# One transformer-style layer: adaptive norms, gated recurrences and a convolutional feed-forward

A Trainium2 kernel in Tile, and a series of changes to it. Each change is traced through the code, then its result is given.

The kernel turns the work into a list of `steps`, each with weight names and a matmul function, and a `side` table of callbacks that run just before a step. Weights arrive by SP DMA into three `raw` buffers, and `w_split` turns each into a high and a low part for three-pass matmuls. Steps 0 to 7 run in a block where all engines keep code order; afterwards only Activation and SP keep it, and Tile orders the rest by the reads and writes it traces. Most working tiles share one tag `s` with 60 slots, and matmul results rotate through eight PSUM banks. `load_rest` loads further constants and computes `lb_sb`, `omlb` and `wrx`, while `table` places the activation-table loads by hand.

## The inputs

The reference program's inputs, by name, type and shape:

~~~text
x: float32 [1, 2048, 1024]
c: float32 [1, 1024]
ln1_g: float32 [1, 1024]
ln2_g: float32 [1, 1024]
w_ada: float32 [1, 1024, 6144]
b_ada: float32 [1, 6144]
w_in: float32 [1, 1024, 3600]
lb_params: float32 [1, 512]
w_gk: float32 [1, 16, 256]
b_gk: float32 [1, 256]
gn_a: float32 [1, 128]
gn_b: float32 [1, 128]
w_out: float32 [1, 1024, 1024]
w_up: float32 [1, 1024, 5632]
conv_w: float32 [1, 3, 5632]
conv_b: float32 [1, 5632]
w_down: float32 [1, 2816, 1024]
lnf_g: float32 [1024]
~~~

## The kernel

This version passes the check below. Parts that the changes do not touch are left out, as marked.

~~~python
from collections import defaultdict
from contextlib import ExitStack
import concourse.bass as bass
import concourse.tile as tile
from concourse import mybir
from concourse.masks import make_identity
from concourse._compat import with_exitstack
F32 = mybir.dt.float32
F32R = mybir.dt.float32r
U8 = mybir.dt.uint8
AF = mybir.ActivationFunctionType
ALU = mybir.AluOpType
AX = mybir.AxisListType
ENG = mybir.EngineType
P = 128
S = 2048
D = 1024
KD = D // P
DFF = 2816
NF = DFF // P
T = 512
NT = T // P
NSUB = S // T
CH = 64
HC = CH // 2
EPS = 1e-6
TINY = 2.0 ** -63
SET_SIGMOID, SET_LNEXP, SET_SILU = 2, 6, 18
DOWN_CHUNKS = [(0, 1), (2, 3), (4, 5), (6, 7), (8,), (9,), (10,)]
UP_BEFORE = [5, 9, 13, 17, 19, 22, 22]
def in_names():
    n = [f"f{h}" for h in range(4)]
    n += [f"ga{i}" for i in range(4)]
    n += ["q0"] + [f"ia{i}" for i in range(4)] + ["q1", "q2", "q3"]
    n += ["kb0", "qb0", "kb1", "qb1"]
    n += [f"vb{i}" for i in range(4)]
    n += [f"gb{i}" for i in range(4)]
    return n
def weight_names():
    n = in_names()
    n += [f"o{dh}{kp}" for dh in range(2) for kp in range(4)]
    for f in range(NF):
        n += [f"ua{f}", f"uv{f}"]
    for ch in DOWN_CHUNKS:
        for dh in range(2):
            n += [f"d{dh}_{kp}" for kp in ch]
    return n
@with_exitstack
def kernel_body(
    ctx: ExitStack,
    tc: tile.TileContext,
    x: bass.AP,
    c: bass.AP,
    g1: bass.AP,
    g2: bass.AP,
    w_ada1: bass.AP,
    b_ada1: bass.AP,
    w_ada: bass.AP,
    b_ada: bass.AP,
    ws: bass.AP,
    wt: bass.AP,
    wr: bass.AP,
    lbp: bass.AP,
    wgk: bass.AP,
    bgk: bass.AP,
    gna: bass.AP,
    gnb: bass.AP,
    cw: bass.AP,
    cb: bass.AP,
    lnf: bass.AP,
    out: bass.AP,
):
    nc = tc.nc
    act, vec, pool, pe, sp = nc.scalar, nc.vector, nc.gpsimd, nc.tensor, nc.sync
    WIDX = {n: i for i, n in enumerate(weight_names())}
    const = ctx.enter_context(tc.tile_pool(name="const", bufs=1))
    rawp = ctx.enter_context(tc.tile_pool(name="rawp", bufs=3))
    wsp = ctx.enter_context(tc.tile_pool(name="wsp", bufs=4))
    slots = ctx.enter_context(tc.tile_pool(name="slots", bufs=60))
    xp = ctx.enter_context(tc.tile_pool(name="xp", bufs=8))
    small = ctx.enter_context(tc.tile_pool(name="small", bufs=3))
    psp = ctx.enter_context(tc.tile_pool(name="psp", bufs=8, space=bass.MemoryType.PSUM))
    ctx.enter_context(
        tc.manual_schedule(engines={ENG.Activation, ENG.SP})
    )
    def slot(dt=F32):
        return slots.tile([P, T], dt, tag="s", name="s")
    def bank():
        return psp.tile([P, T], F32, tag="ps", name="ps")
    def tiny(n, tag):
        return small.tile([P, n], F32, tag=tag, name=tag)
    def table(i):
        act.add_instruction(
            mybir.InstLoadActFuncSet(
                name=nc.get_next_instruction_name(),
                act_func_set_id=i,
                engine=ENG.Activation,
            )
        )
    def split_into(hi, lo, src, hi_engine=None, lo_engine=None):
        if hi_engine is None:
            act.copy(hi, src)
        else:
            hi_engine.tensor_copy(hi, src)
        (lo_engine or vec).tensor_tensor(lo, src, hi.bitcast(F32), op=ALU.subtract)
    def cons(shape, name, dt=F32):
        return const.tile(shape, dt, name=name)
    ident = cons([P, P], "ident")
    c_sb = cons([P, KD], "c_sb")
    g1_sb = cons([P, KD], "g1_sb")
    g2_sb = cons([P, KD], "g2_sb")
    lb_sb = cons([P, 4], "lb_sb")
    omlb = cons([P, 4], "omlb")
    wgk_sb = cons([P, 256], "wgk_sb")
    bgk_sb = cons([P, 2], "bgk_sb")
    gna_sb = cons([P, P], "gna_sb")
    gnb_sb = cons([P, P], "gnb_sb")
    cw_sb = cons([P, 2 * NF, 3], "cw_sb")
    cb_sb = cons([P, 2 * NF], "cb_sb")
    wrx = cons([P, KD, P], "wrx", F32R)
    ones = cons([P, P], "ones")
    resets = cons([P, T], "resets")
    mask = cons([P, P], "mask", U8)
    maskf = slots.tile([P, P], F32, tag="s", name="maskf")
    halo = cons([P, 2 * NF, 2], "halo")
    St = [cons([P, P], f"St{i}") for i in range(6)]
    gain = [cons([P, KD], f"gain{i}") for i in range(2)]
    shift2 = cons([P, KD], "shift2")
    gt = [cons([P, D], f"gt{i}") for i in range(2)]
    b1_sb = cons([P, KD, 2], "b1_sb")
    m1_sb = cons([P, KD, 2], "m1_sb")
    sp.dma_start(c_sb, c)
    sp.dma_start(g1_sb, g1)
    sp.dma_start(b1_sb.rearrange("p k m -> p (k m)"), b_ada1)
    make_identity(nc, ident)
    pool.memset(ones, 1.0)
    pool.memset(resets, 1.0)
    pool.memset(resets.rearrange("p (c t) -> p c t", t=CH)[:, :, 0:1], 0.0)
    pool.memset(maskf, 1.0)
    pool.affine_select(
        out=maskf,
        in_=maskf,
        compare_op=ALU.is_ge,
        fill=0.0,
        base=0,
        pattern=[[1, P]],
        channel_multiplier=-1,
    )
    vec.tensor_copy(mask, maskf)
    pool.memset(halo, 0.0)
    for t_ in St:
        pool.memset(t_, 0.0)
    pool.memset(wgk_sb, 0.0)
    def load_rest():
        sp.dma_start(g2_sb, g2)
        sp.dma_start(lb_sb, lbp)
        sp.dma_start(wgk_sb[0:16], wgk)
        sp.dma_start(wgk_sb[32:48], wgk)
        sp.dma_start(bgk_sb, bgk)
        sp.dma_start(gna_sb, gna)
        sp.dma_start(gnb_sb, gnb)
        sp.dma_start(cw_sb.rearrange("p a b -> p (a b)"), cw)
        sp.dma_start(cb_sb, cb)
        wr_raw = slot()
        sp.dma_start(wr_raw[:, 0:P], wr)
        act.mul(wrx.rearrange("p k m -> p (k m)"), ones[:, 0:1].broadcast_to([P, D]), 0.0)
        wv = wr_raw[:, 0:P].rearrange("p (k r) -> p k r", r=16)
        split_into(wrx[:, :, 0:16], wrx[:, :, 32:48], wv)
        mx, e_, sm = tiny(4, "lba"), tiny(4, "lbb"), tiny(4, "lbc")
        vec.tensor_tensor(mx, lb_sb, lb_sb, op=ALU.max)
        vec.tensor_tensor(mx, lb_sb, mx, op=ALU.subtract)
        act.activation(e_, mx, AF.Exp)
        vec.reciprocal(sm, e_)
        vec.tensor_tensor(sm, e_, sm, op=ALU.mult)
        vec.tensor_tensor(lb_sb, sm, sm, op=ALU.subtract)
        vec.tensor_scalar(omlb, lb_sb, -1.0, 1.0, op0=ALU.mult, op1=ALU.add)
    ada_acc = {}
    def ada_start(j):
        ada_acc[j] = []
        for hh in range(2):
            acc = slot()
            pool.memset(acc, 0.0)
            sp.dma_start(acc[0:1, :], b_ada[j - 2 : j - 1, hh * T : (hh + 1) * T])
            ada_acc[j].append(acc)
    ada_raw = {}
    def ada_load(j, k):
        ada_raw[j, k] = []
        for hh in range(2):
            raw = slot()
            sp.dma_start(raw, w_ada[k * P : (k + 1) * P, (j - 2) * D + hh * T : (j - 2) * D + (hh + 1) * T])
            ada_raw[j, k].append(raw)
    def ada_tile(j, k):
        for acc, raw in zip(ada_acc[j], ada_raw.pop((j, k))):
            vec.scalar_tensor_tensor(acc, raw, c_sb[:, k : k + 1], acc, op0=ALU.mult, op1=ALU.add)
    def ada_columns(j):
        acc = ada_acc.pop(j)
        pt = bank()
        for k in range(KD):
            pe.matmul(
                pt[:, k : k + 1], lhsT=acc[k // 4][:, (k % 4) * P : (k % 4 + 1) * P], rhs=ones[:, 0:1], start=True, stop=True
            )
        return pt
    def ada_rows(j, dst):
        acc = ada_acc.pop(j)
        for dh in range(2):
            pt = bank()
            pe.matmul(pt, lhsT=ones, rhs=acc[dh], start=True, stop=True)
            act.copy(dst[:, dh * T : (dh + 1) * T], pt)
    def ada_norm2():
        pt = ada_columns(4)
        vec.scalar_tensor_tensor(gain[1], pt[:, 0:KD], 1.0, g2_sb, op0=ALU.add, op1=ALU.mult)
        pt = ada_columns(3)
        vec.tensor_copy(shift2, pt[:, 0:KD])
    ada1_raw = {}
    def ada1_load(k):
        ada1_raw[k] = []
        for n in range(4):
            raw = slot()
            sp.dma_start(raw, w_ada1[k, n])
            ada1_raw[k].append(raw)
    ada1_acc = {}
    def ada1_sum(k, n):
        raw = ada1_raw[k][n]
        if n == 0:
            ada1_acc[k] = slot()[:, 0 : 2 * P]
        acc = ada1_acc[k]
        for m in range(2):
            src, cs = raw[:, m * 2 * P : (m + 1) * 2 * P], c_sb[:, 2 * n + m : 2 * n + m + 1]
            if n == 0 and m == 0:
                vec.tensor_scalar(acc, src, cs, None, op0=ALU.mult)
            else:
                vec.scalar_tensor_tensor(acc, src, cs, acc, op0=ALU.mult, op1=ALU.add)
        if n == 3:
            del ada1_raw[k]
    def ada1_end(k):
        acc = ada1_acc.pop(k)
        pt = bank()
        for m in range(2):
            pe.matmul(
                pt[:, m : m + 1], lhsT=acc[:, m * P : (m + 1) * P], rhs=ones[:, 0:1], start=True, stop=True
            )
        vec.tensor_tensor(m1_sb[:, k], pt[:, 0:2], b1_sb[:, k], op=ALU.add)
        vec.scalar_tensor_tensor(
            gain[0][:, k : k + 1], m1_sb[:, k, 0:1], 1.0, g1_sb[:, k : k + 1], op0=ALU.add, op1=ALU.mult
        )
    def rstd_start(parts, n):
        v = tiny(n, f"rv{n}")
        r = tiny(n, f"rr{n}")
        vec.scalar_tensor_tensor(v, parts[:, 0], EPS, parts[:, 1], op0=ALU.add, op1=ALU.add)
        act.activation(r, v, AF.Ln)
        act.activation(r, r, AF.Exp, scale=-0.5)
        return v, r
    def rstd_end(v, r, n):
        t_ = tiny(n, f"rt{n}")
        vec.tensor_tensor(t_, r, r, op=ALU.mult)
        vec.tensor_tensor(t_, t_, v, op=ALU.mult)
        vec.tensor_scalar(t_, t_, -0.5, 1.5, op0=ALU.mult, op1=ALU.add)
        vec.tensor_tensor(r, r, t_, op=ALU.mult)
        return r
    def square_mean(src, dst, n):
        junk = slot()
        act.activation(junk[:, 0 : src.shape[-1]], src, AF.Square, scale=float(n) ** -0.5, accum_out=dst)
    steps = []
    side = defaultdict(list)
    def add(names, mm, kind="early"):
        steps.append((names, mm, kind))
        return len(steps) - 1
    def at(i, fn):
        side[i].append(fn)
    def split_passes(a, b):
        return ((a[0], b[0]), (a[0], b[1]), (a[1], b[0]))
    def feature_mm(h, dst):
        def mm(w):
            pt = bank()
            n = 0
            for k in range(KD):
                for wv, hv in split_passes(w[0], h[k]):
                    pe.matmul(
                        pt, lhsT=wv[:, k * P : (k + 1) * P], rhs=hv, start=(n == 0), stop=(n == 3 * KD - 1)
                    )
                    n += 1
            dst.append(pt)
        return mm
    def token_mm(lhs, i, n, banks):
        def mm(w):
            if i == 0:
                banks.extend(bank() for _ in range(NT))
            for tt in range(NT):
                for k2 in range(2):
                    k = 2 * i + k2
                    ps = split_passes(lhs[k], w[0])
                    for m, (hv, wv) in enumerate(ps):
                        pe.matmul(
                            banks[tt],
                            lhsT=hv[:, tt * P : (tt + 1) * P],
                            rhs=wv[:, k2 * T : (k2 + 1) * T],
                            start=(i == 0 and k2 == 0 and m == 0),
                            stop=(i == n - 1 and k2 == 1 and m == 2),
                        )
        return mm
    def norm_T(xn, sg, dst, k):
        norm_end(norm_turn(xn, k), sg, dst, k, vec)
    def norm_turn(xn, k):
        pt = bank()
        for tt in range(NT):
            src = xn[tt][k // 4][:, (k % 4) * P : (k % 4 + 1) * P]
            pe.transpose(pt[:, tt * P : (tt + 1) * P], src, ident)
        return pt
    def norm_end(pt, sg, dst, k, hi_engine, between=None):
        hf = slot()
        shift = m1_sb[:, k, 1:2] if sg == 0 else shift2[:, k : k + 1]
        act.activation(hf, pt, AF.Identity, scale=gain[sg][:, k : k + 1], bias=shift)
        hi, lo = slot(F32R), slot(F32R)
        if between:
            between()
        split_into(hi, lo, hf, hi_engine)
        dst[k] = (hi, lo)
    xn1 = {}
    hT = {}
    def norm1_load(s):
        xn1[s] = []
        for tt in range(NT):
            r0 = s * T + tt * P
            hv = []
            for hh in range(2):
                t_ = slot()
                sp.dma_start(t_, x[r0 : r0 + P, hh * T : (hh + 1) * T])
                hv.append(t_)
            xn1[s].append(hv)
    def norm1_stats(s):
        parts = tiny(8, "n1p").rearrange("p (h t) -> p h t", t=NT)
        for tt in range(NT):
            for hh in range(2):
                square_mean(xn1[s][tt][hh], parts[:, hh, tt : tt + 1], D)
        r = rstd_end(*rstd_start(parts, 4), 4)
        for tt in range(NT):
            for hh in range(2):
                t_ = xn1[s][tt][hh]
                vec.tensor_scalar(t_, t_, r[:, tt : tt + 1], None, op0=ALU.mult)
        hT[s] = {}
    def norm1_T(s, ks):
        for k in ks:
            norm_T(xn1[s], 0, hT[s], k)
        if 7 in ks:
            del xn1[s]
# ... lines 346 to 348 left out
    def resid_load(s):
        x1[s] = []
        for tt in range(NT):
            t_ = xp.tile([P, D], F32, tag="x", name="x1")
            r0 = s * T + tt * P
            sp.dma_start(t_, x[r0 : r0 + P, :])
            x1[s].append(t_)
    def norm2_scale(s, tt, r):
        hv = []
        for hh in range(2):
            t_ = slot()
            vec.tensor_scalar(t_, x1[s][tt][:, hh * T : (hh + 1) * T], r, None, op0=ALU.mult)
            hv.append(t_)
        xn2.setdefault(s, [None] * NT)[tt] = hv
        h1T.setdefault(s, {})
    r2 = {}
    def norm2_stats(s):
        parts = tiny(8, "n2p").rearrange("p (h t) -> p h t", t=NT)
        for tt in range(NT):
            for hh in range(2):
                square_mean(x1[s][tt][:, hh * T : (hh + 1) * T], parts[:, hh, tt : tt + 1], D)
        r = rstd_end(*rstd_start(parts, 4), 4)
        r2[s] = tiny(4, "r2")
        vec.tensor_copy(r2[s], r)
    def norm2_scales(s):
        for tt in range(NT):
            norm2_scale(s, tt, r2[s][:, tt : tt + 1])
    def norm2_T(s, ks):
        for k in ks:
            norm_T(xn2[s], 1, h1T[s], k)
        if 7 in ks:
            del xn2[s]
    def c3(t_, n=CH):
        return t_.rearrange("p (c t) -> p c t", t=n)
    class Unit:
        def __init__(self, sc, qscale, st, heads):
            self.sc, self.qscale, self.st, self.heads = sc, qscale, st, heads
# ... lines 386 to 430 left out
        def qmul(self, o_, q_, e_):
            if self.qscale == 1.0:
                vec.tensor_tensor(o_, q_, e_, op=ALU.mult)
            else:
                vec.scalar_tensor_tensor(o_, q_, self.qscale, e_, op0=ALU.mult, op1=ALU.mult)
        def stage_c(self):
# ... lines 437 to 446 left out
            for n, hd in enumerate(self.heads):
# ... lines 448 to 459 left out
                )
                self.qp.append(qp)
                if last and hd["lo"]:
                    pool.memset(qp[: hd["lo"]], 0.0)
# ... lines 464 to 467 left out
        def stage_d(self):
# ... lines 469 to 471 left out
            for hd in self.heads:
# ... lines 473 to 495 left out
                for c0 in range(0, P, HC):
                    rs = slice(c0, c0 + HC)
                    mk = mask[rs, c0:P].unsqueeze(1).broadcast_to([HC, NT, P - c0])
                    vec.copy_predicated(sct[rs, :, c0:P], mk, sv[rs, :, c0:P])
                self.sct.append(sct)
            for hd in self.heads:
                lo, hi, v, col = hd["lo"], hd["hi"], hd["v"], hd["col"]
# ... lines 503 to 510 left out
            self.sp = slots.tile([P, NT - 1, P], F32, tag="s", name="sprev")
# ... lines 512 to 520 left out
        def stage_e(self):
            self.ob = []
            for n, hd in enumerate(self.heads):
                lo, hi, v, col = hd["lo"], hd["hi"], hd["v"], hd["col"]
                ob = bank()
                for p in range(NT):
# ... lines 527 to 529 left out
                    pe.matmul(ob[:, ps], lhsT=self.qp[n][:, ps], rhs=sprev, start=False, stop=True)
                self.ob.append(ob)
            nh = len(self.heads)
            ms = tiny(4 * nh, f"oms{nh}")
# ... lines 534 to 552 left out
        def stage_f(self, gn=None):
            self.og = []
            rstd_end(self.v, self.r, 4 * len(self.heads))
            for n, hd in enumerate(self.heads):
                og = slot()
                for p in range(NT):
# ... lines 559 to 567 left out
                    )
                self.og.append(og)
            self.ob = None
        def stage_f2(self):
            for n, hd in enumerate(self.heads):
                for p in range(NT):
                    ps = slice(p * P, (p + 1) * P)
                    vec.tensor_tensor(
                        self.og[n][:, ps],
                        self.og[n][:, ps],
                        hd["gate"][p][:, hd["col"] : hd["col"] + P],
                        op=ALU.mult,
                    )
        def stage_g(self, oT):
            for n, hd in enumerate(self.heads):
                pt = bank()
                for p in range(NT):
                    pe.transpose(pt[:, p * P : (p + 1) * P], self.og[n][:, p * P : (p + 1) * P], ident)
                hi, lo = slot(F32R), slot(F32R)
                split_into(hi, lo, pt)
                oT[hd["idx"]] = (hi, lo)
            self.og = None
    def plan_A(s, hurry):
# ... lines 591 to 620 left out
        if first:
            targets = [pf[0], pf[1], pf[2], pf[3], pkb[0], pkb[1]]
            def start_mm(k):
                def mm(w):
                    if k == 0:
                        for t_ in targets:
                            t_.append(bank())
                    for j, t_ in enumerate(targets):
                        for m, (wv, hv) in enumerate(split_passes(w[0], h[k])):
                            pe.matmul(
                                t_[0],
                                lhsT=wv[:, j * P : (j + 1) * P],
                                rhs=hv,
                                start=(k == 0 and m == 0),
                                stop=(k == KD - 1 and m == 2),
                            )
                return mm
            for k in range(KD):
                i = add([f"s{k}"], start_mm(k))
# ... lines 640 to 644 left out
        def section(name, banks, src=h, prev=None, n=4):
            w4 = []
            def token(tt):
                def mm(w):
                    w4.extend(w)
                    pt = bank()
                    m = 0
                    for kp in range(4):
                        for k2 in range(2):
                            for hv, wv in split_passes(src[2 * kp + k2], w4[kp]):
                                pe.matmul(
                                    pt,
                                    lhsT=hv[:, tt * P : (tt + 1) * P],
                                    rhs=wv[:, k2 * T : (k2 + 1) * T],
                                    start=(m == 0),
                                    stop=(m == 23),
                                )
                                m += 1
                    banks.append(pt)
                return mm
            for tt in range(NT):
                names = [f"{name}{i}" for i in range(4)] if tt == 0 else []
                tick[f"{name}{tt}"] = add(names, token(tt), "hold" if tt < NT - 1 else "late")
        def rb_mm(w):
            pt = bank()
            n = 0
            for k in range(KD):
                for hv in h[k]:
                    pe.matmul(pt, lhsT=wrx[:, k, :], rhs=hv, start=(n == 0), stop=(n == 2 * KD - 1))
                    n += 1
            pr.append(pt)
        section("ga", bga)
        tick["rb"] = add([], rb_mm)
# ... lines 678 to 692 left out
        def evac_f(hd):
            pt = pf[hd].pop()
            if hd == 0:
                table(SET_SIGMOID)
            sg[hd], kk[hd] = slot(), slot()
            act.activation(sg[hd], pt, AF.Sigmoid)
            act.activation(kk[hd], pt, AF.Sigmoid, scale=-1.0)
            pool.tensor_scalar(kk[hd], kk[hd], omlb[:, hd : hd + 1], None, op0=ALU.mult)
            vec.tensor_scalar_max(sg[hd], sg[hd], TINY)
        for hd in range(4):
            at(tick[f"f{hd}"] + 1, lambda hd=hd: evac_f(hd))
        def evac_ga(tt):
            pt = bga[tt]
            t_ = slot()
            act.activation(t_, pt, AF.Sigmoid)
            vec.tensor_tensor(t_, t_, pt, op=ALU.mult)
            tv = t_.rearrange("p (n t) -> p n t", t=P)
            pool.tensor_tensor(tv, tv, gna_sb.unsqueeze(1).broadcast_to([P, 4, P]), op=ALU.mult)
            ga.append(t_)
            bga[tt] = None
            if tt == NT - 1:
                table(SET_LNEXP)
        def evac_copy(banks, dst, tt):
            t_ = slot()
            act.copy(t_, banks[tt])
            dst.append(t_)
            banks[tt] = None
        graw = []
# ... lines 721 to 725 left out
        def gate_gb():
            table(SET_SIGMOID)
            for g_ in graw:
                t_ = slot()
                act.activation(t_, g_, AF.Sigmoid)
                vec.tensor_tensor(t_, t_, g_, op=ALU.mult)
                gb.append(t_)
            graw.clear()
            table(SET_LNEXP)
        def logf(hd):
            act.activation(sg[hd], sg[hd], AF.Ln, scale=omlb[:, hd : hd + 1], bias=lb_sb[:, hd : hd + 1])
            units[hd].lf = sg[hd]
            units[hd].k = kk[hd]
            sg[hd] = kk[hd] = None
        def evac_r():
            gx["r"] = slot()
            act.copy(gx["r"], pr.pop())
        def take_q(u, lst):
            u.q = lst.pop()
        def gk(j):
# ... lines 746 to 749 left out
            act.activation(a, pt, AF.Abs, bias=bias)
            vec.tensor_scalar(m, pt, bias, 0.0, op0=ALU.add, op1=ALU.min)
            act.activation(a, a, AF.Exp, scale=-1.0)
            act.activation(a, a, AF.Ln, bias=1.0)
# ... lines 754 to 757 left out
        def evac_kb(j):
            t_ = slot()
            act.copy(t_, pkb[j].pop())
            gunits[j].k = t_
        def evac_qb(j):
            t_ = slot()
            act.copy(t_, pqb[j].pop())
            gunits[j].q = t_
# ... lines 766 to 792 left out
        D_ = [tick["q0"] + 2, v3 + 3, v3 + 4, v3 + 5]
# ... lines 794 to 810 left out
        def out_evac0():
            for tt in range(NT):
                xt = x1[s][tt][:, 0:T]
                vec.tensor_tensor(xt, xt, ob0[tt], op=ALU.add)
            ob0.clear()
# ... lines 816 to 835 left out
        def __init__(self, s):
            self.s = s
        def __getitem__(self, k):
            return hT[self.s][k]
    def plan_ffn(sg):
# ... lines 841 to 844 left out
        def conv_unit(f, m, pa, pv):
            res = []
            for idx, pt in ((f, pa), (NF + f, pv)):
# ... lines 848 to 855 left out
                vec.tensor_copy(hl, pt[:, T - 2 : T])
                res.append(t_)
            ta, tv = res
            act.activation(ta, ta, AF.Silu)
# ... lines 860 to 864 left out
        def up_half(f, m):
            def mm(w):
                if w:
                    wk[f] = w
                pts = []
                for wi in range(2):
                    feature_mm(h1T[subs[m]], pts)([wk[f][wi]])
                if m == 0 and f == 1:
                    norm2_T(subs[1], range(KD))
                conv_unit(f, m, *pts)
                if m:
                    del wk[f]
            return mm
        def up_mm(f):
            def mm(w):
                for m in range(2):
                    pts = []
                    for wi in range(2):
                        feature_mm(h1T[subs[m]], pts)([w[wi]])
                    conv_unit(f, m, *pts)
                if f == NF - 1:
                    for s in subs:
                        del h1T[s]
            return mm
        def down_mm(ch, dh):
            def mm(w):
                dcol = slice(dh * T, (dh + 1) * T)
                for tok in range(2 * NT):
                    m, tt = divmod(tok, NT)
                    pt = bank()
                    n, tot = 0, 6 * len(ch)
                    for ki, kp in enumerate(ch):
                        for k2 in range(2):
                            for hv, wv in split_passes(acts[(2 * kp + k2, m)], w[ki]):
                                pe.matmul(
                                    pt,
                                    lhsT=hv[:, tt * P : (tt + 1) * P],
                                    rhs=wv[:, k2 * T : (k2 + 1) * T],
                                    start=(n == 0),
                                    stop=(n == tot - 1),
                                )
                                n += 1
                    xt = x1[subs[m]][tt][:, dcol]
                    vec.tensor_tensor(xt, xt, pt, op=ALU.add)
                if dh == 1:
                    drop(ch)
            return mm
        def drop(ch):
            for kp in ch:
                for k2 in range(2):
                    for m in range(2):
                        del acts[(2 * kp + k2, m)]
        def down_last(ch):
            kp = ch[0]
            def mm(w):
                parts = tiny(16, "fp").rearrange("p (h t) -> p h t", t=2 * NT)
                vr = {}
                def finish(tok):
                    m, tt = divmod(tok, NT)
                    xt = x1[subs[m]][tt]
                    r = rstd_end(*vr.pop(tok), 1)
                    x0 = xt[:, 0:T]
                    act.activation(x0, x0, AF.Identity, scale=r)
                    pool.tensor_tensor(x0, x0, lnf_sb[0], op=ALU.mult)
                    vec.scalar_tensor_tensor(xt[:, T:D], xt[:, T:D], r, lnf_sb[1], op0=ALU.mult, op1=ALU.mult)
                    r0 = subs[m] * T + tt * P
                    sp.dma_start(out[r0 : r0 + P, :], xt)
                for tok in range(2 * NT):
                    m, tt = divmod(tok, NT)
                    for dh in range(2):
                        pt = bank()
                        n = 0
                        for k2 in range(2):
                            for hv, wv in split_passes(acts[(2 * kp + k2, m)], w[dh]):
                                pe.matmul(
                                    pt,
                                    lhsT=hv[:, tt * P : (tt + 1) * P],
                                    rhs=wv[:, k2 * T : (k2 + 1) * T],
                                    start=(n == 0),
                                    stop=(n == 5),
                                )
                                n += 1
                        xt = x1[subs[m]][tt][:, dh * T : (dh + 1) * T]
                        vec.tensor_tensor(xt, xt, pt, op=ALU.add)
                        square_mean(xt, parts[:, dh, tok : tok + 1], D)
                    if tok == 2 * NT - 1:
                        w_split(cur[1] + 2)
                    if tok:
                        finish(tok - 1)
                    vr[tok] = rstd_start(parts[:, :, tok : tok + 1], 1)
                finish(2 * NT - 1)
                drop(ch)
            return mm
        lnf_sb = []
        def load_lnf():
            for hh in range(2):
                lnf_sb.append(slot())
                sp.dma_start(lnf_sb[hh], lnf[:, hh * T : (hh + 1) * T])
        def up(f):
            return add([f"ua{f}", f"uv{f}"], up_mm(f))
        def down(ci):
            ch = DOWN_CHUNKS[ci]
            if ci == len(DOWN_CHUNKS) - 1:
                return add([f"d{dh}_{ch[0]}" for dh in range(2)], down_last(ch))
            i = None
            for dh in range(2):
                j = add([f"d{dh}_{kp}" for kp in ch], down_mm(ch, dh))
                i = j if i is None else i
            return i
        add(["ua0", "uv0"], up_half(0, 0))
        add(["ua1", "uv1"], up_half(1, 0), "hold")
        add([], up_half(0, 1), "late")
        add([], up_half(1, 1), "late")
        f = 2
        for ci in range(len(DOWN_CHUNKS)):
            while f < UP_BEFORE[ci]:
                up(f)
                f += 1
            info[f"d{ci}"] = down(ci)
        at(info["first"], lambda: table(SET_SILU))
        at(info["d5"], lambda: table(SET_LNEXP))
        at(info["d5"], load_lnf)
        return info
    def plan_norm1(s, i0, i1, per=2, ahead=1):
        at(i0, lambda: norm1_load(s))
        at(i0 + ahead, lambda: norm1_stats(s))
        for n in range(KD // per):
            at(i1 + n, lambda n=n: norm1_T(s, range(per * n, per * (n + 1))))
    def plan_norm2(s, i0, i1):
        at(i0, lambda: norm2_stats(s))
        at(i1 - 1, lambda: norm2_scales(s))
        for n in range(4):
            at(i1 + n, lambda n=n: norm2_T(s, (2 * n, 2 * n + 1)))
    ada_seq = [(j, k) for j in (2, 4, 3, 5) for k in range(KD)]
    def plan_ada(i0, i1):
        def one(j, k):
            if k == 0:
                ada_start(j)
            ada_tile(j, k)
            if k == KD - 1:
                if j == 2:
                    ada_rows(2, gt[0])
                elif j == 3:
                    ada_norm2()
                elif j == 5:
                    ada_rows(5, gt[1])
        for n, (j, k) in enumerate(ada_seq):
            i = i0 + 3 * n if j == 2 else i1 + n - KD
            at(i - 1, lambda j=j, k=k: ada_load(j, k))
            at(i, lambda j=j, k=k: one(j, k))
    for sgi in range(2):
        s0, s1 = 2 * sgi, 2 * sgi + 1
        tick0, end0 = plan_A(s0, False)
        if sgi == 0:
            plan_ada(tick0["ga0"] + 1, end0 + 1)
        plan_norm1(s1, tick0["gb0"], tick0["gb3"] + 1)
        tick1, end1 = plan_A(s1, True)
        plan_norm2(s0, tick1["rb"], tick1["gb3"] + 1)
        info = plan_ffn(sgi)
        if sgi == 0:
            plan_norm1(s1 + 1, info["d5"] - 2, info["d5"] + 1, 8, 2)
    seq = [n for names, _, _ in steps for n in names]
    raws, wsplit = {}, {}
    cur = [0, 0]
    RAW_AHEAD, SPLIT_AHEAD = 4, 2
    def w_dma(upto):
        while cur[0] < min(upto, len(seq)):
            i = cur[0]
            t_ = rawp.tile([P, D], F32, tag="raw", name="raw")
            if seq[i][0] == "s":
                t_ = t_[:, 0 : 6 * P]
                sp.dma_start(t_, ws[int(seq[i][1:])])
            else:
                sp.dma_start(t_, wt[WIDX[seq[i]]])
            raws[i] = t_
            cur[0] += 1
    def w_split(upto):
        while cur[1] < min(upto, len(seq)):
            i = cur[1]
            w_dma(i + 1)
            hi = wsp.tile([P, D], F32R, tag="whi", name="whi")
            lo = wsp.tile([P, D], F32R, tag="wlo", name="wlo")
            raw = raws.pop(i)
            if seq[i][0] in "od":
                g_ = gt[0 if seq[i][0] == "o" else 1][:, int(seq[i][1]) * T : (int(seq[i][1]) + 1) * T]
                rv = raw.rearrange("p (k n) -> p k n", n=T)
                vec.tensor_tensor(rv, rv, g_.unsqueeze(1).broadcast_to([P, 2, T]), op=ALU.mult)
            n = raw.shape[-1]
            split_into(hi[:, 0:n], lo[:, 0:n], raw, lo_engine=pool if n < D else None)
            wsplit[i] = (hi, lo)
            cur[1] += 1
    act.activation(c_sb, c_sb, AF.Silu)
    table(SET_LNEXP)
    norm1_load(0)
    for k in range(3):
        ada1_load(k)
        w_dma(k + 1)
    norm1_stats(0)
    ptr = 0
    with tc.manual_schedule(engines={ENG.Activation, ENG.DVE, ENG.PE, ENG.Pool, ENG.SP}):
        def start_h(k):
            pt = norm_turn(xn1[0], k)
            ada1_end(k)
            norm_end(pt, 0, hT[0], k, None, lambda: start_sums(k + 1, range(2)))
            start_sums(k + 1, range(2, 4))
        def start_sums(k, ns):
            if k < KD:
                for n in ns:
                    ada1_sum(k, n)
        w_split(1)
        start_sums(0, range(4))
        start_h(0)
        for k in range(KD):
            if k + 3 < KD:
                ada1_load(k + 3)
            w_dma(k + 4)
            if k + 1 < KD:
                start_h(k + 1)
            w_split(k + 2)
            mm = steps[k][1]
            mm([wsplit.pop(k)])
            ptr += 1
            if k == 6:
                load_rest()
        del xn1[0]
    for i, (names, mm, kind) in enumerate(steps):
        if i < KD:
            continue
        w_split(ptr + len(names))
        w = [wsplit.pop(ptr + n) for n in range(len(names))]
        ptr += len(names)
        for fn in side.pop(i, ()):
            fn()
        if kind == "early":
            w_split(ptr + 2)
        w_dma(min(ptr + 4, cur[1] + 3))
        mm(w)
        if kind == "late":
            w_split(ptr + 2)
    for fn in side.pop(len(steps), ()):
        fn()
    assert not side
_OUT = (S, D)
def layouts(inputs):
    import numpy as np
    f = lambda n: np.asarray(inputs[n])
    w_in, w_out, w_up, w_down = f("w_in")[0], f("w_out")[0], f("w_up")[0], f("w_down")[0]
    def feat(w, c0):
        return w[:, c0 : c0 + P].reshape(KD, P, P).transpose(1, 0, 2).reshape(P, D)
    def tok(w, kp, c0):
        return w[2 * P * kp : 2 * P * (kp + 1), c0 : c0 + T].reshape(2, P, T).transpose(1, 0, 2).reshape(P, D)
    QA, FA, IA, GA, QB, KB, VB, GB, RB = 0, 512, 1024, 1536, 2048, 2304, 2560, 3072, 3584
    def one(n):
        if n[0] == "f":
            return feat(w_in, FA + P * int(n[1:]))
        if n[:2] == "qb":
            return feat(w_in, QB + P * int(n[2:]))
        if n[:2] == "kb":
            return feat(w_in, KB + P * int(n[2:]))
        if n[0] == "q":
            return feat(w_in, QA + P * int(n[1:]))
        if n[:2] in ("ga", "ia", "vb", "gb"):
            return tok(w_in, int(n[2:]), {"ga": GA, "ia": IA, "vb": VB, "gb": GB}[n[:2]])
        if n[0] == "o":
            return tok(w_out, int(n[2]), T * int(n[1]))
        if n[:2] == "ua":
            return feat(w_up, P * int(n[2:]))
        if n[:2] == "uv":
            return feat(w_up, DFF + P * int(n[2:]))
        dh, kp = n[1:].split("_")
        return tok(w_down, int(kp), T * int(dh))
    wt = np.stack([one(n) for n in weight_names()])
    w_ada, b_ada = f("w_ada")[0], f("b_ada")[0].reshape(6, D)
    ada1 = np.stack([w_ada[:, D : 2 * D], w_ada[:, 0:D]], axis=1)
    ada1 = ada1.reshape(KD, P, 2, KD, P).transpose(3, 1, 0, 2, 4)
    col = lambda a: a.reshape(-1, P).T
    rep = lambda a: np.broadcast_to(a.reshape(1, -1), (P, a.size))
    arrays = {
        "x": f("x")[0],
        "c": col(f("c")[0]),
        "g1": col(f("ln1_g")[0]),
        "g2": col(f("ln2_g")[0]),
        "w_ada1": ada1.reshape(KD, P, 4, T).transpose(0, 2, 1, 3),
        "b_ada1": b_ada[[1, 0]].reshape(2, KD, P).transpose(2, 1, 0).reshape(P, 2 * KD),
        "w_ada": w_ada[:, 2 * D :],
        "b_ada": b_ada[2:],
        "ws": np.concatenate([w_in[:, FA : FA + T], w_in[:, KB : KB + 2 * P]], axis=1).reshape(KD, P, 6 * P),
        "wt": wt,
        "wr": w_in[:, RB : RB + 16].reshape(KD, P, 16).transpose(1, 0, 2).reshape(P, P),
        "lbp": col(f("lb_params")[0]),
        "wgk": f("w_gk")[0],
        "bgk": col(f("b_gk")[0]),
        "gna": rep(f("gn_a")[0]),
        "gnb": rep(f("gn_b")[0]),
        "cw": f("conv_w")[0].reshape(3, 2 * NF, P).transpose(2, 1, 0).reshape(P, 6 * NF),
        "cb": col(f("conv_b")[0]),
        "lnf": rep(f("lnf_g")),
    }
    return {n: np.ascontiguousarray(a) for n, a in arrays.items()}
def kernel(**inputs):
    import concourse.bacc as bacc
    from concourse.bass_utils import run_bass_kernel_spmd
    arrays = layouts(inputs)
    nc = bacc.Bacc("TRN2", target_bir_lowering=False, num_devices=1, dynamic_dma_scratch_size=1024)
    args = [
        nc.dram_tensor(f"in_{n}", a.shape, mybir.dt.from_np(a.dtype), kind="ExternalInput").ap()
        for n, a in arrays.items()
    ]
    args.append(nc.dram_tensor("out", _OUT, F32, kind="ExternalOutput").ap())
    with tile.TileContext(nc) as tc:
        kernel_body(tc, *args)
    r = run_bass_kernel_spmd(nc, [{f"in_{n}": a for n, a in arrays.items()}], core_ids=[0])
    return r.results[0]["out"].reshape(1, S, D)
~~~

## The check

Each version is built for the chip and then run in the instruction-level simulator with its race detector on. The run must end, and the outputs must be finite and agree with the reference within bounds. A version can fail by a data race (a PSUM bank conflict among them), a semaphore race, a deadlock, NaN or inf, wrong values, a read of memory that it has not written, or a refusal by the build. The simulator fills memory that was never written with NaN and refuses most reads of bytes that still belong to an earlier tile. Tile gives a tile its slot at its first write; tiles of one tag take their slots in the order in which the code first writes them, while other ready work may be reordered; a deadlock over slots is found when the kernel is built.

## Change 1, to the kernel above

~~~diff
--- before.py
+++ after.py
@@ -13,6 +13,7 @@
 AX = mybir.AxisListType
 ENG = mybir.EngineType
 P = 128
+MARKS = []
 S = 2048
 D = 1024
 KD = D // P
@@ -1017,6 +1018,7 @@
         tick0, end0 = plan_A(s0, False)
         if sgi == 0:
             plan_ada(tick0["ga0"] + 1, end0 + 1)
+            at(tick0["ga0"], load_rest)
         plan_norm1(s1, tick0["gb0"], tick0["gb3"] + 1)
         tick1, end1 = plan_A(s1, True)
         plan_norm2(s0, tick1["rb"], tick1["gb3"] + 1)
@@ -1084,8 +1086,6 @@
             mm = steps[k][1]
             mm([wsplit.pop(k)])
             ptr += 1
-            if k == 6:
-                load_rest()
         del xn1[0]
     for i, (names, mm, kind) in enumerate(steps):
         if i < KD:
@@ -1093,11 +1093,18 @@
         w_split(ptr + len(names))
         w = [wsplit.pop(ptr + n) for n in range(len(names))]
         ptr += len(names)
+        MARKS.append((nc.get_next_instruction_name(), f"side{i}"))
         for fn in side.pop(i, ()):
+            import inspect
             fn()
+            try:
+                nm=inspect.getsource(fn).strip()[:60]
+            except Exception: nm=repr(fn)
+            MARKS.append((nc.get_next_instruction_name(), f"END side{i} {nm}"))
         if kind == "early":
             w_split(ptr + 2)
         w_dma(min(ptr + 4, cur[1] + 3))
+        MARKS.append((nc.get_next_instruction_name(), f"mm{i} {names}"))
         mm(w)
         if kind == "late":
             w_split(ptr + 2)
~~~

The change removes the `load_rest()` call at `k == 6`, registers `load_rest` as a side callback at `tick0["ga0"]`, and adds `MARKS` bookkeeping. Two things are to be checked: whether every read of `omlb` in `evac_f` comes after the write of `omlb` in `load_rest`, and whether the `Exp` in `load_rest` runs while the loaded activation table holds that function.

`omlb` is written by one line, `vec.tensor_scalar(omlb, lb_sb, -1.0, 1.0, ...)` in `load_rest`. The `f` banks get their `stop` at `k == KD - 1`, in step 7, and `at(tick[f"f{hd}"] + 1, ...)` puts `evac_f` one step on, at step 8. That is also `ga0`, the step after the eight start-up steps. `side[8]` runs in order of registration, and `plan_A` has registered the four `evac_f` calls before `at(tick0["ga0"], load_rest)` is reached. So `pool.tensor_scalar(kk[hd], kk[hd], omlb[:, hd : hd + 1], ...)` is emitted with no earlier write to depend on.

`evac_f(0)` also emits `table(SET_SIGMOID)`, and Activation keeps code order, so the `Exp` now comes behind that load. The Trainium skill (ScalarE: Activation LUTs) gives exp as the anchor of other sets and says that a missing function writes a wrong result without a fault, which a load put before the activation normally prevents. Even a wrong `e_` would raise nothing, and `sm - sm` would cancel it as long as `sm` is finite, so the Pool read of never-written `omlb` is the fault that is met. Without that check `kk` would be scaled by whatever the bytes of `omlb` held.

Verdict: it reads memory that it has not written, or goes out of bounds.

Result: the version read memory that it had not written, or went out of bounds.

~~~text
RuntimeError: Attempt to read data for sbuf tensor omlb_83 (id: 11) accessed memory that's uninitialized
~~~

## Change 2, to the kernel above

~~~diff
--- before.py
+++ after.py
@@ -13,6 +13,7 @@
 AX = mybir.AxisListType
 ENG = mybir.EngineType
 P = 128
+MARKS = []
 S = 2048
 D = 1024
 KD = D // P
@@ -161,7 +162,7 @@
         sp.dma_start(gnb_sb, gnb)
         sp.dma_start(cw_sb.rearrange("p a b -> p (a b)"), cw)
         sp.dma_start(cb_sb, cb)
-        wr_raw = slot()
+        wr_raw = rawp.tile([P, D], F32, tag="raw", name="raw")
         sp.dma_start(wr_raw[:, 0:P], wr)
         act.mul(wrx.rearrange("p k m -> p (k m)"), ones[:, 0:1].broadcast_to([P, D]), 0.0)
         wv = wr_raw[:, 0:P].rearrange("p (k r) -> p k r", r=16)
@@ -1084,20 +1085,26 @@
             mm = steps[k][1]
             mm([wsplit.pop(k)])
             ptr += 1
-            if k == 6:
-                load_rest()
         del xn1[0]
+    load_rest()
     for i, (names, mm, kind) in enumerate(steps):
         if i < KD:
             continue
         w_split(ptr + len(names))
         w = [wsplit.pop(ptr + n) for n in range(len(names))]
         ptr += len(names)
+        MARKS.append((nc.get_next_instruction_name(), f"side{i}"))
         for fn in side.pop(i, ()):
+            import inspect
             fn()
+            try:
+                nm=inspect.getsource(fn).strip()[:60]
+            except Exception: nm=repr(fn)
+            MARKS.append((nc.get_next_instruction_name(), f"END side{i} {nm}"))
         if kind == "early":
             w_split(ptr + 2)
         w_dma(min(ptr + 4, cur[1] + 3))
+        MARKS.append((nc.get_next_instruction_name(), f"mm{i} {names}"))
         mm(w)
         if kind == "late":
             w_split(ptr + 2)
~~~

The change calls `load_rest()` once after the start-up block instead of at `k == 6`, takes `wr_raw` from `rawp`, and adds `MARKS` bookkeeping. Two things are to be checked: whether `wr_raw` gets one of the three `raw` buffers without waiting on work queued behind its DMA, and whether `lb_sb`, `omlb` and `wrx` are written before `evac_f`, `logf` and `rb_mm` read them.

When the start-up loop ends, its last pass has run `w_dma(11)` and `w_split(9)`. Raw tiles 9 and 10 are loaded and unsplit, so two of the three buffers are held. The third belonged to tile 8, whose two readers, the `act.copy` and the subtract of `split_into`, are already emitted. `wr_raw` waits on those alone. Its own readers, the `split_into` on `wrx`, are emitted inside the same `load_rest`. At step 8 `w_split(12)` splits tiles 9 and 10 before it asks for tile 11, so that tile too waits only on earlier work, and SP is not blocked there by something later.

`load_rest()` now stands before the main loop. `evac_f` and `logf` are side callbacks and `rb_mm` is a step after `ga`; all are emitted from that loop, so Tile traces the writes of `lb_sb`, `omlb` and `wrx` first and makes the readers wait. The last table loaded ahead of it is `SET_LNEXP`, which serves the `Exp`; `table(SET_SIGMOID)` follows in `evac_f(0)`. `MARKS` only collects names.

Verdict: it passes the check.

Result: the version passed the check.

## Change 3, on top of change 2

~~~diff
--- before.py
+++ after.py
@@ -162,7 +162,7 @@
         sp.dma_start(gnb_sb, gnb)
         sp.dma_start(cw_sb.rearrange("p a b -> p (a b)"), cw)
         sp.dma_start(cb_sb, cb)
-        wr_raw = rawp.tile([P, D], F32, tag="raw", name="raw")
+        wr_raw = slot()
         sp.dma_start(wr_raw[:, 0:P], wr)
         act.mul(wrx.rearrange("p k m -> p (k m)"), ones[:, 0:1].broadcast_to([P, D]), 0.0)
         wv = wr_raw[:, 0:P].rearrange("p (k r) -> p k r", r=16)
@@ -1018,6 +1018,7 @@
         tick0, end0 = plan_A(s0, False)
         if sgi == 0:
             plan_ada(tick0["ga0"] + 1, end0 + 1)
+            at(tick0["ga0"], load_rest)
         plan_norm1(s1, tick0["gb0"], tick0["gb3"] + 1)
         tick1, end1 = plan_A(s1, True)
         plan_norm2(s0, tick1["rb"], tick1["gb3"] + 1)
@@ -1085,8 +1086,9 @@
             mm = steps[k][1]
             mm([wsplit.pop(k)])
             ptr += 1
+            if k == 6:
+                load_rest()
         del xn1[0]
-    load_rest()
     for i, (names, mm, kind) in enumerate(steps):
         if i < KD:
             continue
@@ -1104,7 +1106,6 @@
         if kind == "early":
             w_split(ptr + 2)
         w_dma(min(ptr + 4, cur[1] + 3))
-        MARKS.append((nc.get_next_instruction_name(), f"mm{i} {names}"))
         mm(w)
         if kind == "late":
             w_split(ptr + 2)
~~~

The change returns `wr_raw` to `slot()`, calls `load_rest` at `k == 6` and again as a side callback at `tick0["ga0"]`, and drops one `MARKS` line. Two things are to be checked: whether the second call leaves `lb_sb`, `omlb` and `wrx` with the values their readers need, and whether its extra `s` tile gets a slot without a circular wait.

The call at `k == 6` writes `omlb` before the main loop, so the `evac_f` callbacks of step 8 read a written tile. The second call is registered behind them, and Tile holds its writes until those reads are done. It reloads `lb_sb`, then `mx` is `lb_sb` minus itself, zero, and `sm` is `e_` times its reciprocal. `sm - sm` makes `lb_sb` 0 and `omlb` 1, as in the first call, for any finite `e_` with a finite reciprocal; the `Exp` running behind `table(SET_SIGMOID)` drops out. `wrx` is zeroed and refilled from the same `wr` before step `rb` reads it.

The `s` tiles with readers still to come at step 8 are 16 in `hT[0]`, eight in `sg` and `kk`, two from `evac_kb` and two from `ada_load(2, 0)`. `wr_raw` makes 29 of 60. The eight `xn1[0]` tiles have had their last readers emitted in the start-up block. On SP, the raw DMAs ahead of this `wr_raw` end at tile 11, and `w_split(12)` has emitted the splits of all of them before the callbacks run, so no DMA ahead of `wr_raw` waits on a later split.

Verdict: it passes the check.

Result: the version passed the check.

## Change 4, on top of change 3

~~~diff
--- before.py
+++ after.py
@@ -1105,7 +1105,8 @@
             MARKS.append((nc.get_next_instruction_name(), f"END side{i} {nm}"))
         if kind == "early":
             w_split(ptr + 2)
-        w_dma(min(ptr + 4, cur[1] + 3))
+        w_dma(ptr + 4)
+        MARKS.append((nc.get_next_instruction_name(), f"mm{i} {names}"))
         mm(w)
         if kind == "late":
             w_split(ptr + 2)
~~~

The change replaces the bound `min(ptr + 4, cur[1] + 3)` on `w_dma` in the main loop by `ptr + 4` and restores a `MARKS` line. Two things are to be checked: whether each `raw` tile gets one of three `rawp` buffers without waiting on a `w_split` emitted later, and whether the Activation work before that `w_split` needs no DMA queued behind it on SP.

A section's first step runs `w_split(ptr + len(names))`, advances `ptr` by four, and, being `"hold"`, skips `w_split(ptr + 2)`. At `ga0` this leaves `ptr`, `cur[0]` and `cur[1]` all at 12, and `w_dma(16)` emits raw tiles 12 to 15. Three fill `rawp`. The fourth needs tile 12's buffer, whose readers come with the `w_split` after the `"late"` step, three steps on. The sections that follow repeat this pattern.

SP keeps code order, so every later DMA stands behind the fourth tile. Among these is `ada_load`, emitted every third step from `ga0` and then in 24 consecutive steps; SP is the first writer of its two `s` tiles. Tiles of one tag are first written in code order, so a bank evacuation on Activation emitted after such a load, which opens with `t_ = slot()`, waits for them. In the first section that has such a load and then an evacuation between its first step and its late split, the split's `act.copy(hi, src)` stands behind that evacuation. The fourth raw DMA waits for the split, the split for the evacuation, the evacuation for `ada_load`, and `ada_load` for the raw DMA on SP.

Verdict: it deadlocks.

Result: the version deadlocked.

~~~text
DeadlockException: Deadlock detected!
Tile raw_1084 (needed by I-1085, InstDMACopy from kernel.py::1040) is waiting for a slot of tag 'raw' (without tag= or offset=, a tile's tag is its name) of pool 'rawp' (bufs=3); all of that tag's slots are held by raw_1078, raw_1080, raw_1082.
If the tiles on a line above must be live at the same time, raise bufs= for their tag or give some of them another tag.
  line 1183, in kernel: with tile.TileContext(nc) as tc:
~~~

## Change 5, on top of change 2

~~~diff
--- before.py
+++ after.py
@@ -162,7 +162,7 @@
         sp.dma_start(gnb_sb, gnb)
         sp.dma_start(cw_sb.rearrange("p a b -> p (a b)"), cw)
         sp.dma_start(cb_sb, cb)
-        wr_raw = rawp.tile([P, D], F32, tag="raw", name="raw")
+        wr_raw = slot()
         sp.dma_start(wr_raw[:, 0:P], wr)
         act.mul(wrx.rearrange("p k m -> p (k m)"), ones[:, 0:1].broadcast_to([P, D]), 0.0)
         wv = wr_raw[:, 0:P].rearrange("p (k r) -> p k r", r=16)
@@ -1103,7 +1103,7 @@
             MARKS.append((nc.get_next_instruction_name(), f"END side{i} {nm}"))
         if kind == "early":
             w_split(ptr + 2)
-        w_dma(min(ptr + 4, cur[1] + 3))
+        w_dma(ptr + 4)
         MARKS.append((nc.get_next_instruction_name(), f"mm{i} {names}"))
         mm(w)
         if kind == "late":
~~~

The change takes `wr_raw` from `slot()` instead of `rawp` and lets `w_dma` in the main loop run to `ptr + 4` without the `cur[1] + 3` bound. Two things are to be checked: whether the `wr_raw` tile of `load_rest` gets its `s` slot in order, and whether the unsplit `raw` tiles fit the three `rawp` buffers across the `hold` steps.

`load_rest()` is emitted after the start-up block, when every earlier `s` tile has had its first write emitted. Of the 60 slots, the 16 tiles of `hT[0]` still have readers ahead; the eight of `xn1[0]` have none. `wr_raw` takes the next slot in order, and its readers stand in the same function, so this place holds.

In the main loop a `"hold"` step skips `w_split(ptr + 2)`. At `ga0`, `w_split(12)` leaves `cur[1]` and `cur[0]` at 12, equal to `ptr`, and `w_dma(16)` asks for four raw tiles against three buffers. The later sections do the same. The fourth DMA needs the first tile's split, which is emitted only after the section's `"late"` step. SP keeps code order, so the `ada_load` DMAs that `plan_ada` emits meanwhile are stuck behind it, and they are the first writes of two `s` tiles. In the first section where an evacuation such as `evac_copy` comes between such a load and the late split, it must first-write its own `s` tile after those, so Activation stops there. The split's `act.copy` is queued behind it on Activation, and the circle is closed.

Verdict: it deadlocks.

Result: the version deadlocked.

~~~text
DeadlockException: Deadlock detected!
Tile raw_1059 (needed by I-1060, InstDMACopy from kernel.py::1039) is waiting for a slot of tag 'raw' (without tag= or offset=, a tile's tag is its name) of pool 'rawp' (bufs=3); all of that tag's slots are held by raw_1053, raw_1055, raw_1057.
If the tiles on a line above must be live at the same time, raise bufs= for their tag or give some of them another tag.
  line 1181, in kernel: with tile.TileContext(nc) as tc:
~~~

## Change 6, on top of change 3

~~~diff
--- before.py
+++ after.py
@@ -1086,8 +1086,6 @@
             mm = steps[k][1]
             mm([wsplit.pop(k)])
             ptr += 1
-            if k == 6:
-                load_rest()
         del xn1[0]
     for i, (names, mm, kind) in enumerate(steps):
         if i < KD:
@@ -1105,7 +1103,8 @@
             MARKS.append((nc.get_next_instruction_name(), f"END side{i} {nm}"))
         if kind == "early":
             w_split(ptr + 2)
-        w_dma(min(ptr + 4, cur[1] + 3))
+        w_dma(ptr + 4)
+        MARKS.append((nc.get_next_instruction_name(), f"mm{i} {names}"))
         mm(w)
         if kind == "late":
             w_split(ptr + 2)
~~~

The change removes the `load_rest()` call at `k == 6`, leaving the side callback at `tick0["ga0"]`, calls `w_dma(ptr + 4)` without the second bound, and restores a `MARKS` line. Two things are to be checked: whether `omlb` is written before `evac_f` reads it, and whether every `raw` DMA finds a free `rawp` buffer without depending on a later `w_split`.

With the `k == 6` call gone, `omlb` is first written by the callback at `tick0["ga0"]`. The `f` banks stop in step 7, so `evac_f` sits at step 8, the same step, and `plan_A` registered it earlier. Its Pool multiply reads `omlb` before any write. That fault shows only when the kernel executes; slots are resolved earlier, while it is built.

The slots fail there. In a section's first step `cur[1]` equals `ptr` and the `"hold"` kind emits no further split, so `w_dma(ptr + 4)` leaves four unsplit tiles; at `ga0` they are 12 to 15. `rawp` has three buffers. The fourth tile depends on the `w_split` behind the `"late"` step, three steps later, and SP, in code order, holds every DMA after it. `ada_load` DMAs fall in those steps and first-write two `s` tiles. Since one tag is first written in code order, the `t_ = slot()` of an evacuation emitted after such a load waits for them on Activation. In the first section where that evacuation comes before the late split, the split's `act.copy` follows it on Activation: raw DMA, split, evacuation and `ada_load` wait on one another in a ring.

Verdict: it deadlocks.

Result: the version deadlocked.

~~~text
DeadlockException: Deadlock detected!
Tile raw_1060 (needed by I-1061, InstDMACopy from kernel.py::1040) is waiting for a slot of tag 'raw' (without tag= or offset=, a tile's tag is its name) of pool 'rawp' (bufs=3); all of that tag's slots are held by raw_1054, raw_1056, raw_1058.
If the tiles on a line above must be live at the same time, raise bufs= for their tag or give some of them another tag.
  line 1181, in kernel: with tile.TileContext(nc) as tc:
~~~

## Change 7, to the kernel above

~~~diff
--- before.py
+++ after.py
@@ -1084,9 +1084,8 @@
             mm = steps[k][1]
             mm([wsplit.pop(k)])
             ptr += 1
-            if k == 6:
-                load_rest()
         del xn1[0]
+    load_rest()
     for i, (names, mm, kind) in enumerate(steps):
         if i < KD:
             continue
~~~

The change moves the single `load_rest()` call from `k == 6` inside the start-up loop to just after the fully manual schedule block, before the main step loop. Two things are to be checked: whether `omlb` and `wrx` are written before `evac_f` and `rb_mm` read them, and whether `wr_raw` gets its `s` slot and its DMA without a circular wait between SP and Activation.

`load_rest()` stands after the block that runs steps 0 to 7 and before the loop that runs the rest. That loop skips `i < KD`, and `side` is popped only in it and after it, so every `evac_f` is emitted after `vec.tensor_scalar(omlb, ...)`. `rb_mm` is a step after the `ga` section, so it is traced after the writes of `wrx`, by the zeroing `act.mul` and by `split_into`. Tile makes each reader wait for the write traced before it. The `Exp` runs under `SET_LNEXP`, loaded ahead of `norm1_load(0)`; `table(SET_SIGMOID)` comes first with `evac_f(0)`.

For `wr_raw`, the `s` tiles with readers still to come are the 16 of `hT[0]`, out of 60 slots; the `xn1[0]` and `ada1` tiles have had all readers emitted. On SP, the raw tiles queued ahead end at index 10, and each took a buffer whose split was already emitted. So the `wr` DMA waits on earlier work alone. Activation's copy in `split_into` waits on that DMA, and its `Exp` on the `lb_sb` DMA ahead of it; neither needs a DMA emitted later.

Verdict: it passes the check.

Result: the version passed the check.
